# A change to a kernel

A Trainium2 kernel in raw Bass. Each change is traced through the code before it is run; then its result is given, and at the end why.

## The inputs

From the reference program:

~~~python
D_MODEL = 2048
BATCH = 1
SEQ = 256
DEPTH = 2
N_MIXERS = 2
PLE_DIM = 256
CONV_K = 31
FFN_CONV_K = 3
D_FF = 5632
DIFF_HEAD_DIM = 128
DIFF_HEADS = D_MODEL // (2 * DIFF_HEAD_DIM)
Q_BLOCK = 128
N_CONV_LAYERS = (DEPTH + 1) // 2
N_ATTN_LAYERS = DEPTH // 2
RMS_EPS = 1e-6
LN_EPS = 1e-5
MASK_VALUE = -1e30
kernel_name = "hybrid_conformer_conv_diff_attn_convffn"
_drawn_inputs = setup_inputs
def setup_inputs(seed: int = 0) -> dict:
    key = jax.random.key(seed)
    ks = jax.random.split(key, 32)
    D, F, dh = D_MODEL, D_FF, DIFF_HEAD_DIM
    na, nb = N_CONV_LAYERS, N_ATTN_LAYERS
    nrm = lambda k, shape, s: jax.random.normal(k, shape, jnp.float32) * s
    gain = lambda k, shape: 1.0 + 0.05 * jax.random.normal(k, shape, jnp.float32)
    return {
        "x": nrm(ks[0], (BATCH, SEQ, D), 1.0),
        "p": nrm(ks[1], (DEPTH, BATCH, SEQ, PLE_DIM), 1.0),
        "pre_mix_g": gain(ks[2], (DEPTH, D)),
        "post_mix_g": gain(ks[3], (DEPTH, D)),
        "conv_w_pw1": nrm(ks[4], (na, D, 2 * D), D ** -0.5),
        "conv_b_pw1": nrm(ks[5], (na, 2 * D), 0.02),
        "conv_w_dw": nrm(ks[6], (na, CONV_K, D), CONV_K ** -0.5),
        "conv_b_dw": nrm(ks[7], (na, D), 0.02),
        "conv_ln_g": gain(ks[8], (na, D)),
        "conv_ln_b": nrm(ks[9], (na, D), 0.02),
        "conv_w_pw2": nrm(ks[10], (na, D, D), D ** -0.5),
        "conv_b_pw2": nrm(ks[11], (na, D), 0.02),
        "attn_w_qkv": nrm(ks[12], (nb, D, 3 * D), D ** -0.5),
        "attn_lambda_q1": nrm(ks[13], (nb, dh), 0.1),
        "attn_lambda_k1": nrm(ks[14], (nb, dh), 0.1),
        "attn_lambda_q2": nrm(ks[15], (nb, dh), 0.1),
        "attn_lambda_k2": nrm(ks[16], (nb, dh), 0.1),
        "attn_subln_g": gain(ks[17], (nb, 2 * dh)),
        "attn_w_o": nrm(ks[18], (nb, D, D), D ** -0.5),
        "pre_ffn_g": gain(ks[19], (DEPTH, D)),
        "post_ffn_g": gain(ks[20], (DEPTH, D)),
        "ffn_w_in": nrm(ks[21], (DEPTH, D, 2 * F), D ** -0.5),
        "ffn_w_dw": nrm(ks[22], (DEPTH, FFN_CONV_K, 2 * F), FFN_CONV_K ** -0.5),
        "ffn_w_out": nrm(ks[23], (DEPTH, F, D), F ** -0.5),
        "ple_pre_g": gain(ks[24], (DEPTH, D)),
        "ple_w_gate": nrm(ks[25], (DEPTH, D, D), D ** -0.5),
        "ple_b_gate": nrm(ks[26], (DEPTH, D), 0.02),
        "ple_w_proj": nrm(ks[27], (DEPTH, PLE_DIM, D), PLE_DIM ** -0.5),
        "ple_post_g": gain(ks[28], (DEPTH, D)),
    }
def setup_inputs(seed=0):
    import zlib
    import numpy as np
    out = dict(_drawn_inputs(seed))
    spreads = {}
    factors = {'attn_lambda_q1': 64.0,
     'attn_lambda_k1': 54.752,
     'attn_subln_g': 2.691,
     'ple_pre_g': 4.48,
     'ple_b_gate': 24.143,
     'attn_lambda_q2': 6.281,
     'attn_lambda_k2': 6.853}
    for name, (base, spread) in spreads.items():
        noise = np.random.default_rng([zlib.crc32(name.encode()), seed]).standard_normal(out[name].shape)
        drawn = base * np.exp(spread * noise) if base else spread * noise
        out[name] = __import__('jax').numpy.asarray(drawn.astype(out[name].dtype))
    for name, factor in factors.items():
        out[name] = (out[name] * factor).astype(out[name].dtype)
    return out
~~~

## The kernel

This version passes the check below. Parts that the changes do not touch are left out, as marked.

~~~python
import math
from contextlib import ExitStack
import concourse.bass as bass
from concourse import mybir
F32 = mybir.dt.float32
F32R = mybir.dt.float32r
ALU = mybir.AluOpType
ACT = mybir.ActivationFunctionType
AX_X = mybir.AxisListType.X
P = 128
RING = 4
UNIT_KT = 2
UNIT_N = 512
PAIR_N = UNIT_N // 2
RMS_EPS = 1e-6
LN_EPS = 1e-5
MASK = -1e30
class Tally:
    def __init__(self, sem):
        self.sem, self.n, self.loop = sem, 0, None
    def mark(self, ins):
        ins.then_inc(self.sem, 1)
        self.n += 1
    def value(self):
        return self.n if self.loop is None else self.loop[0] * self.loop[1] + self.n
    def enter(self, i, per):
        self.loop = (i, per, self.n)
    def leave(self, count):
        _, per, start = self.loop
        assert self.n - start == per, (self.n - start, per)
        self.n, self.loop = start + per * count, None
def plus(i, per, k):
    return k if i is None else i * per + k
def trunk(nc, t, out):
    D = t["x"].shape[2]
    T = t["x"].shape[1]
    FF = t["ffn_w_out"].shape[1]
    DEPTH = t["p"].shape[0]
    PLE = t["p"].shape[3]
    CK = t["conv_w_dw"].shape[1]
    FK = t["ffn_w_dw"].shape[1]
    DH = t["attn_lambda_q1"].shape[1]
    HEADS = D // (2 * DH)
    KT = D // P
    FT = FF // P
    HALVES = T // P
    NC = D // UNIT_N
    UPC = KT // UNIT_KT
    FUPC = FT // UNIT_KT
    PIECES = NC * HALVES
# ... lines 51 to 56 left out
    place, UNITS = {}, 0
# ... lines 58 to 61 left out
        place[name] = UNITS
# ... lines 63 to 71 left out
    ADD = {"mix0": 0, "ffn0": 1, "ple0": 2, "mix1": 3, "ffn1": 4, "ple1": 5}
    LEFT = {"mix0": 0, "ln": 1, "ffn0": 2, "ple0": 3, "mix1": 4, "attn": 5, "ffn1": 6, "ple1": 7}
# ... lines 74 to 92 left out
    ident = sb("ident", [P, P])
    ones = sb("ones", [P, P])
    p_rows = sb("p_rows", [P, HALVES, PLE])
    p_x = sb("p_x", [P, PLE // P, 2, T], F32R)
    stat = sb("stat", [P, HALVES, NC])
    hstat = sb("hstat", [P, HALVES, NC])
    ssum = sb("ssum", [P, HALVES])
    meansq = sb("meansq", [P, HALVES])
    rstd = sb("rstd", [P, HALVES])
    rstd_all = sb("rstd_all", [P, T])
# ... lines 103 to 121 left out
    for layer in range(DEPTH):
# ... lines 123 to 132 left out
    arena = top[0]
    SLOT = 4096
    top[0] += 4 * FT * 2 * T
    def tenant(at, name, shape, dt=F32):
        assert at % 32 == 0
        return nc.alloc_sbuf_tensor_at(name, shape, dt, offset=at)
# ... lines 139 to 142 left out
    gain = tenant(work, "gain", [P, D])
# ... lines 144 to 151 left out
    v_conv = tenant(arena + 5 * SLOT, "v_conv", [P, KT, T])
    glu = tenant(arena + 9 * SLOT, "glu", [P, 4, T])
    glu_gate = tenant(arena + 10 * SLOT, "glu_gate", [P, 2, T])
    wconv = tenant(arena + 11 * SLOT, "wconv", [P, n_of["conv"]])
    diag = tenant(arena + 11 * SLOT + SLOT // 2, "diag", [P, 2, P])
    tap_diag = tenant(arena + 12 * SLOT, "tap_diag", [P, 2, 2, PE_TAPS, P])
    last_diag = tenant(arena + 17 * SLOT, "last_diag", [P, 2, PE_TAPS_LAST - PE_TAPS, P])
# ... lines 159 to 165 stand in the diff
    v_sb = tenant(arena + 8 * SLOT, "v_sb", [P, HALVES, D])
    w_t = tenant(arena + 12 * SLOT, "w_t", [P, HEADS, 3, P])
    lam_rows = tenant(arena + 12 * SLOT, "lam_rows", [P, 4, P])
    score = tenant(arena + 15 * SLOT, "score", [P, 2, 2, T])
    probs = tenant(arena + 21 * SLOT, "probs", [P, 2, T])
    wts = tenant(arena + 21 * SLOT + SLOT // 2, "wts", [P, 2, T])
    assert top[0] <= nc.sbuf_usable_end, (top[0], nc.sbuf_usable_end)
    ctx = ExitStack()
    with ctx:
        def sem(name):
            return ctx.enter_context(nc.semaphore(name))
        ps = ctx.enter_context(nc.psum_tensor("ps", [P, 8, UNIT_N], F32))
        tiles = ps[:].rearrange("p b (k t) -> p (b k) t", t=T)
# ... lines 179 to 182 left out
        units_used = sem("units_used")
# ... lines 184 to 195 left out
        var_ready = sem("var_ready")
        rstd_ready = sem("rstd_ready")
        hn_ready = sem("hn_ready")
        turned = sem("turned")
        x_hi = sem("x_hi")
        x_ready = sem("x_ready")
        rstd_all_ready = sem("rstd_all_ready")
        p_turned = sem("p_turned")
        p_hi = sem("p_hi")
        p_ready = sem("p_ready")
        stats_done = sem("stats_done")
# ... lines 207 to 239 left out
        pv_done = sem("pv_done")
        o_copied = sem("o_copied")
        ostats_done = sem("ostats_done")
        lam_sums = sem("lam_sums")
# ... lines 244 to 249 stand in the diff
            return u + 1
        def is_split(u):
            return u + RING + 1
        def raw_free(u):
            return u + 1
        def piece(n):
            c, half = divmod(n, HALVES)
            return c, half, slice(UNIT_N * c, UNIT_N * (c + 1))
        def wait_chunk(engine, name, c, half, units):
            if half == 0:
                engine.wait_ge(half_made, c + (made_before[name] + 1))
            else:
                engine.wait_ge(units_used, units)
# ... lines 263 to 279 left out
        def _(sp):
# ... lines 281 to 284 left out
            def token_stage(name, w, units, chunks_per_loop=1):
                wv = w.rearrange("(k p) n -> p k n", p=P)
                with sp.Fori(0, w.shape[1] // (UNIT_N * chunks_per_loop)) as i:
                    for n in range(chunks_per_loop * units):
                        cc, j = divmod(n, units)
                        u = place[name] + n
                        columns = bass.ds(i * (chunks_per_loop * UNIT_N) + cc * UNIT_N, UNIT_N)
# ... lines 292 to 309 left out
            for c in range(NC):
                columns = slice(UNIT_N * c, UNIT_N * (c + 1))
# ... lines 312 to 329 left out
            for n in range(PIECES):
                c, half, columns = piece(n)
# ... lines 332 to 335 left out
        def _(pool):
# ... lines 337 to 362 left out
            for layer in range(DEPTH):
# ... lines 364 to 381 left out
                pool.wait_ge(h_updated, PIECES * (ADD[f"ffn{layer}"] + 1))
# ... lines 383 to 390 left out
        def _(act):
            act.sem_inc(stats_done, 1)
            act.sem_inc(hstats_done, 1)
            def split(i, per, first, n):
                for u in range(first, first + n):
                    act.wait_ge(landed[u % RING], plus(i, 32 * per // RING, 32 * (u // RING + 1)))
                    act.wait_ge(units_used, plus(i, per, slot_free(u)))
                    nc.scalar.copy(w_hi[:, u % RING], raw[:, u % RING]).then_inc(hi_split, 1)
# ... lines 399 to 403 left out
            def col(name, k=0):
                return cols[:, bass.ds(k + col_at[name], 1)]
            def h_squares(norm, add=None, pieces=range(PIECES)):
                for n in pieces:
                    c, half, columns = piece(n)
                    if add is None:
                        act.wait_ge(x_landed[c], 16)
                    else:
                        act.wait_ge(h_updated, PIECES * ADD[add] + n + 1)
                    act.wait_ge(hstats_done, PIECES * HNORM[norm] + n + 1)
                    nc.scalar.activation(h_sink[:], h[:, half, columns], ACT.Square,
                                         accum_out=hstat[:, half, c:c + 1]).then_inc(hstats_done, 1)
            def x_high(left, scale, kts=range(KT)):
# ... lines 417 to 423 stand in the diff
                    act.wait_ge(stats_done, k + (half + 1))
# ... lines 425 to 439 stand in the diff
                dst = {"cols": cols, "conv": wconv}[of]
                nc.scalar.copy(dst[:, start:start + rows], ps[:, 4 + g // 4, P * (g % 4):P * (g % 4) + rows]).then_inc(cols_ready, 1)
            act.wait_ge(cols_ready, len(groups))
            split(None, 0, 0, 1)
            x_high("mix0", lambda kt: col("pre_mix_g", kt), range(KT // 2))
            split(None, 0, 1, RING - 1)
            x_high("mix0", lambda kt: col("pre_mix_g", kt), range(KT // 2, KT))
            def glu_chunk(i, c, s, last):
# ... lines 448 to 451 left out
                for k in range(RING):
                    split(i, per, first + 2 * RING + k, 1)
                    while n < 2 * taps * (k + 1) // RING:
                        q, tap = divmod(n, taps)
                        ins = nc.scalar.activation(diagonal_tap(s, q, tap), ident[:], ACT.Copy,
                                                   scale=wconv[:, bass.ds(c * 2 + (q + tap * KT), 1)])
                        n += 1
                ins.then_inc(diags_made, 1)
                act.wait_ge(units_used, plus(i, per, used(first + UPC)))
# ... lines 461 to 479 left out
            nc.scalar.copy(var_all[:], ps[:, 5, 0:T]).then_inc(var_copied, 1)
            for g in range(KT // 2):
                act.wait_ge(scaled, g + 1)
                for kt in range(2 * g, 2 * g + 2):
                    nc.scalar.activation(v_conv[:, kt], v_conv[:, kt], ACT.Silu, bias=col("conv_ln_b", kt),
                                         scale=col("conv_ln_g", kt)).then_inc(silu_ln, 1)
# ... lines 486 to 502 left out
            for layer in range(DEPTH):
                if layer == 1:
# ... lines 505 to 534 left out
                    def copy_v(c):
                        act.wait_ge(units_used, used(place["v"] + UPC * (c + 1)))
# ... lines 537 to 560 left out
                    x_high("attn", head_gain, range(0, 4))
                    for b in range(BLOCKS - BPC, BLOCKS):
                        o_squares(b)
                    x_high("attn", head_gain, range(4, 12))
                    split(None, 0, place["wo"] + RING, 2)
                    x_high("attn", head_gain, range(12, KT))
# ... lines 567 to 573 stand in the diff
                    def ahead(k):
                        split(i, per, first + UPC + RING + k, 1)
                    split(i, per, first + 2 * RING, RING)
                    act.wait_ge(units_used, plus(i, per, used(first + UPC)))
                    act.wait_ge(mid_ready, c + (layer * CH_FFN + 1))
                    nc.scalar.copy(ext[:, :, FK - 1:], ps[:, 4 * s:4 * s + 4, T:2 * T]).then_inc(low_copied, 1)
                    ahead(0)
                    act.wait_ge(set_free, c + (sets_before[f"up{layer}"] + 3))
                    for f in range(4):
                        ins = nc.scalar.activation(acc[:, f], ext[:, f, 0:T], ACT.Copy,
                                                   scale=col(f"ffn_tap{layer}0", c * 2 + (f if f < 2 else FT + f - 2)))
# ... lines 585 to 590 left out
                    nc.scalar.copy(mid[:, bass.ds(c * 2, 2), 0], prod[:]).then_inc(mid_hi, 1)
# ... lines 592 to 595 left out
                def down_chunk(i, c, cc, last):
                    per, first = 2 * FUPC, place[f"down{layer}"] + FUPC * (c if i is None else cc)
                    split(i, per, first + 2 * RING, FUPC - RING - 1)
                    y_squares(c * HALVES + PIECES * ADD[f"ffn{layer}"], lambda half: ps[:, c * HALVES + half], c,
                              lambda half: wait_chunk(act, f"down{layer}", c, half, plus(i, per, used(first + FUPC))))
# ... lines 601 to 611 left out
                def squares(c):
                    y_squares(c * HALVES + PIECES * ADD[f"ple{layer}"],
                              lambda half: z[:, half, bass.ds(c * UNIT_N, UNIT_N)], c,
                              lambda half: act.wait_ge(z_done, c * HALVES + (PIECES * layer + half + 1)))
                def project(c):
                    act.wait_ge(units_used, used(place[f"proj{layer}"] + c + 1))
                    b = (2 * c + 2) % (2 * NC)
                    nc.scalar.copy(z[:, :, UNIT_N * c:UNIT_N * (c + 1)], ps[:, b:b + 2]).then_inc(proj_ready, 1)
                def gate(i, c, tail=0):
# ... lines 621 to 631 left out
                last = layer + 1 == DEPTH
# ... lines 633 to 637 left out
        def _(dve):
# ... lines 639 to 642 left out
            step = Tally(dve_step)
            stats = [0]
            def split(i, per, first, n):
                for u in range(first, first + n):
                    dve.wait_ge(hi_split, plus(i, per, u + 1))
                    dve.wait_ge(units_used, plus(i, per, slot_free(u)))
                    nc.vector.tensor_tensor(w_lo[:, u % RING], raw[:, u % RING], w_hi[:, u % RING].bitcast(F32),
                                            ALU.subtract).then_inc(split_done, 1)
# ... lines 651 to 655 left out
            def col(name, k=0):
                return cols[:, bass.ds(k + col_at[name], 1)]
            def inverse_root(partial, count):
                stats[0] += 1
                step.mark(nc.vector.tensor_reduce(ssum[:], partial[:], AX_X, ALU.add))
                dve.wait_ge(dve_step, step.value())
                nc.vector.tensor_scalar(meansq[:], ssum[:], 1.0 / count, RMS_EPS, ALU.mult, ALU.add).then_inc(var_ready, 1)
            def h_rows(norm):
                dve.wait_ge(hstats_done, PIECES * (HNORM[norm] + 1) + 1)
                inverse_root(hstat, D)
                dve.wait_ge(rstd_ready, stats[0])
                for n in range(PIECES):
                    _, half, columns = piece(n)
                    nc.vector.tensor_scalar(hn[:, half, columns], h[:, half, columns], rstd[:, half:half + 1], None,
# ... lines 670 to 703 stand in the diff
                    nc.vector.tensor_scalar(diag[:, half], ident[:], source(half), None, ALU.mult).then_inc(diag_ready, 1)
            def rstd_diagonals():
                diagonals(lambda half: rstd[:, half:half + 1])
            rstd_tiles = rstd_all[:].unsqueeze(1).to_broadcast([P, 4, T])
            def add_bias(c, made, product, dst, scale=None):
                for half in range(HALVES):
                    made(half)
                    rows = bias[:, bass.ds(c * UNIT_N, UNIT_N)]
                    if scale is None:
                        ins = nc.vector.tensor_tensor(dst(half), product(half), rows, ALU.add)
# ... lines 714 to 721 stand in the diff
            dve.wait_ge(cols_ready, len(groups))
            x_low("mix0", lambda kt: col("pre_mix_g", kt), range(KT // 2))
            split(None, 0, 1, RING - 1)
            x_low("mix0", lambda kt: col("pre_mix_g", kt), range(KT // 2, KT))
            nc.vector.tensor_scalar(lam[:, 6:8], cols[:, col_at["attn_subln_g"]:col_at["attn_subln_g"] + 2],
                                    1.0 - LAMBDA_INIT, None, ALU.mult).then_inc(pads_clear, 1)
            def glu_chunk(i, c, s, last):
# ... lines 729 to 731 left out
                nc.vector.tensor_tensor(glu[:], ps[:, 4 * s:4 * s + 4, 0:T], glu[:], ALU.add).then_inc(glu_added, 1)
                dve.wait_ge(gates_ready, c + 1)
                nc.vector.tensor_tensor(u_ext[:, bass.ds(c * 2, 2), PAD:], glu[:, 0:2], glu_gate[:],
                                        ALU.mult).then_inc(glu_done, 1)
                dve.wait_ge(glu_done, c + 2)
                made = [None, None]
                for tap in range(taps_of_pe(last), CK):
                    for q in range(2):
                        kt = c * 2 + q
                        if made[q] is not None:
                            dve.wait_ge(dve_step, made[q])
# ... lines 743 to 746 left out
                        else:
                            ins = nc.vector.scalar_tensor_tensor(
# ... lines 749 to 756 left out
                dve.wait_ge(dve_step, made[1])
                both = v_conv[:, bass.ds(c * 2, 2)]
                nc.vector.tensor_tensor(both, ps[:, 4 * s:4 * s + 2, 0:T], both, ALU.add).then_inc(set_free, 1)
# ... lines 760 to 769 left out
            for g in range(KT // 2):
                part = v_conv[:, 2 * g:2 * g + 2]
                nc.vector.tensor_tensor(part, part, mean, ALU.subtract).then_inc(centered, 1)
            dve.wait_ge(var_turned, 1)
            stats[0] += 1
            nc.vector.tensor_scalar(meansq[:], ps[:, 6:8, 0:1].rearrange("p a b -> p (a b)"), LN_EPS, None,
                                    ALU.add).then_inc(var_ready, 1)
            dve.wait_ge(rstd_ready, stats[0])
            diagonals(lambda half: rstd[:, half:half + 1])
            dve.wait_ge(spread, 1)
            scale = ps[:, 3, 0:T].unsqueeze(1).to_broadcast([P, 2, T])
            for g in range(KT // 2 + 2):
                if g < KT // 2:
                    part = v_conv[:, 2 * g:2 * g + 2]
                    nc.vector.tensor_tensor(part, part, scale, ALU.mult).then_inc(scaled, 1)
                if g >= 2:
                    tiles_of = slice(2 * (g - 2), 2 * (g - 2) + 2)
                    dve.wait_ge(x_hi, KT * LEFT["ln"] + 2 * (g - 1))
                    nc.vector.tensor_tensor(x[:, tiles_of, 1], v_conv[:, tiles_of], x[:, tiles_of, 0].bitcast(F32),
                                            ALU.subtract).then_inc(x_ready, 2)
            def token_stage(name, add, biases=False, done=0):
                dve.wait_ge(gain_landed, 16 * (ADD[add] + 1))
                if biases:
                    dve.wait_ge(bias_landed, 16)
                def post(i, c):
                    bank = lambda half: ps[:, c * HALVES + half]
                    if biases:
                        end = place[name] + UPC * (1 if i is not None else c + 1)
                        add_bias(c, lambda half: wait_chunk(dve, name, c, half, plus(i, UPC, used(end))), bank, bank)
                    times_gain(c * HALVES + PIECES * ADD[add], c, bank, i is None and c == NC - 1)
                if done:
                    chunk(None, place[name], lambda: post(None, 0), done=done)
                peeled = int(done > 0)
                with dve.Fori(0, NC - 1 - peeled) as i:
                    step.enter(i, HALVES)
                    chunk(i, place[name] + UPC * peeled, lambda: post(i, i + 1 if peeled else i))
# ... lines 806 to 815 stand in the diff
                        split(i, per, first + 2 * RING, RING)
                        dve.wait_ge(low_copied, c + (sets_before["qk"] + 1))
                        step.mark(nc.vector.tensor_tensor(qk[:, c], ps[:, 4 * s:4 * s + 4, 0:T], qk[:, c], ALU.add))
                        if not last:
                            split(i, per, first + UPC + RING, 1)
                        dve.wait_ge(dve_step, step.value())
                        nc.vector.tensor_tensor(qk[:, c], qk[:, c], rstd_tiles, ALU.mult).then_inc(set_free, 1)
                        if not last:
                            split(i, per, first + UPC + RING + 1, RING - 1)
                    dve.wait_ge(rstd_all_ready, 2)
# ... lines 826 to 831 left out
                    for k in range(2):
                        nc.vector.tensor_tensor_reduce(lam_rows[:, 2 * k], lam_rows[:, 2 * k], lam_rows[:, 2 * k + 1], 1.0, 0.0,
                                                       ALU.mult, ALU.add, lam[:, k:k + 1]).then_inc(lam_sums, 1)
# ... lines 835 to 837 left out
                    dve.wait_ge(dve_step, step.value())
                    step.mark(nc.vector.tensor_scalar(lam[:, 5:6], lam[:, 4:5], -LAMBDA_INIT, None, ALU.add))
                    qk_chunk(None, CH_QK - 1, 1, True)
                    def maxima(a):
# ... lines 842 to 847 left out
                        dve.wait_ge(dve_step, step.value())
                        step.mark(nc.vector.tensor_reduce(nmax[:, b], score[:, b, :, 0:n], AX_X, ALU.max))
                        dve.wait_ge(dve_step, step.value())
                        nc.vector.tensor_scalar(nmax[:, b], nmax[:, b], -1.0, None, ALU.mult).then_inc(max_ready, 1)
                    def weights(a):
# ... lines 853 to 855 left out
                        dve.wait_ge(dve_step, step.value())
# ... lines 857 to 860 left out
                        dve.wait_ge(dve_step, step.value())
                        nc.vector.scalar_tensor_tensor(wts[:, b, 0:n], probs[:, 1, 0:n], coef[:, b, 1:2], wts[:, b, 0:n],
                                                       ALU.mult, ALU.add).then_inc(wts_ready, 1)
# ... lines 864 to 868 left out
                    def head_means(c):
# ... lines 870 to 872 left out
                        nc.vector.tensor_scalar(omean[:, mine], ostat[:, mine], 1.0 / (2 * DH), RMS_EPS, ALU.mult, ALU.add).then_inc(var_ready, 1)
                    def head_norm(c):
                        dve.wait_ge(rstd_ready, stats[0])
                        dve.wait_ge(o_copied, BPC * (c + 1))
                        for half in range(HALVES):
                            part = hn[:, half, UNIT_N * c:UNIT_N * (c + 1)].rearrange("p (a e) -> p a e", e=2 * DH)
                            nc.vector.tensor_tensor(part, part, orstd[:, 2 * c:2 * c + 2, half].unsqueeze(2).to_broadcast([P, 2, 2 * DH]),
                                                    ALU.mult).then_inc(hn_ready, 1)
# ... lines 881 to 900 left out
                    x_low("attn", head_gain, range(0, 4))
                    head_means(NC - 1)
                    x_low("attn", head_gain, range(4, 8))
                    head_norm(NC - 1)
                    x_low("attn", head_gain, range(8, 12))
# ... lines 906 to 916 stand in the diff
                    number = c + (layer * CH_FFN + 1)
                    def ahead(k):
                        split(i, per, first + UPC + RING + k, 1)
                    def taps(tap):
                        for f in range(4):
                            ins = nc.vector.scalar_tensor_tensor(
# ... lines 923 to 927 left out
                    dve.wait_ge(low_copied, c + (sets_before[f"up{layer}"] + 1))
                    part = ext[:, :, FK - 1:]
                    step.mark(nc.vector.tensor_tensor(part, ps[:, 4 * s:4 * s + 4, 0:T], part, ALU.add))
                    dve.wait_ge(dve_step, step.value())
                    nc.vector.tensor_tensor(part, part, rstd_tiles, ALU.mult).then_inc(set_free, 1)
# ... lines 933 to 935 left out
                    dve.wait_ge(dve_step, step.value())
# ... lines 937 to 939 left out
                    nc.vector.tensor_tensor(prod[:], sil[:], acc[:, 2:4], ALU.mult).then_inc(prod_done, 1)
# ... lines 941 to 945 left out
                dve.wait_ge(rstd_all_ready, (1, 3)[layer])
                with dve.Fori(0, CH_FFN // 2) as i:
                    step.enter(i, 4)
                    for s in range(2):
                        up_chunk(i, i * 2 + s, s)
# ... lines 951 to 969 stand in the diff
                            wait_chunk(dve, f"gate{layer}", 0, half, used(place[f"gate{layer}"] + UPC))
                        else:
                            end = place[f"gates{layer}"] + UPC * (c if i is None else 1)
                            wait_chunk(dve, f"gates{layer}", c - 1, half, plus(i, UPC, used(end)))
                    if i is not None or c:
                        dve.wait_ge(z_done, c * HALVES + PIECES * layer)
                    add_bias(c, made, lambda half: ps[:, c * HALVES + half], lambda half: sig[:, half],
                             lambda half: rstd[:, half:half + 1])
                    dve.wait_ge(proj_ready, NC * layer + (NC if i is not None or c else 1))
                    for half in range(HALVES):
                        dve.wait_ge(sig_done, c * HALVES + (PIECES * layer + half + 1))
                        part = z[:, half, bass.ds(c * UNIT_N, UNIT_N)]
                        nc.vector.tensor_tensor(part, part, sig[:, half], ALU.mult).then_inc(z_done, 1)
                    times_gain(c * HALVES + PIECES * ADD[f"ple{layer}"], c,
                               lambda half: z[:, half, bass.ds(c * UNIT_N, UNIT_N)], i is None and c == NC - 1)
                last = layer + 1 == DEPTH
                dve.wait_ge(bias_landed, 16 * (layer + 2))
                dve.wait_ge(gain_landed, 16 * (ADD[f"ple{layer}"] + 1))
# ... lines 988 to 990 left out
                with dve.Fori(0, NC - 2) as i:
                    step.enter(i, HALVES)
                    chunk(i, place[f"gates{layer}"], lambda: gate_post(i, i + 1))
                    step.leave(NC - 2)
                if not last:
                    chunk(None, place[f"gates{layer}"] + UPC * (NC - 2), lambda: gate_post(None, NC - 1), True)
                else:
                    split(None, 0, place[f"gates{layer}"] + UPC * (NC - 2) + RING, UPC - RING)
# ... lines 999 to 1005 stand in the diff
            pe.sem_inc(pe_taps, 2)
            mm = nc.tensor.matmul
            def turn(n_before, chunks):
                for c in chunks:
                    pe.wait_ge(hn_ready, n_before + HALVES * (c + 1))
                    for half in range(HALVES):
                        for kt in range(4 * c, 4 * c + 4):
                            ins = nc.tensor.transpose(tiles[:, kt, P * half:P * (half + 1)], hn[:, half, P * kt:P * (kt + 1)], ident[:])
                    ins.then_inc(turned, HALVES)
            def turn_h(add, chunks):
                for c in chunks:
                    for n in range(4 * HALVES):
                        half, kt = (0, n) if n < 4 else (1, n - 4)
                        kt += 4 * c
                        if n == 0:
# ... lines 1021 to 1028 stand in the diff
                    ins = mm(ps[:, bank, P * half:P * (half + 1)], ones[:], diag[:, half], start=True, stop=True)
                ins.then_inc(spread, 1)
            def feature_chunk(i, per, name, s, c, left, n, between=None):
                def product(j, blocks):
                    u = place[name] + n * UPC + j
                    pe.wait_ge(split_done, plus(i, per, is_split(u)))
                    for q in range(UNIT_KT):
                        kt = UNIT_KT * j + q
                        for f in blocks:
                            columns = slice(P * f, P * (f + 1))
                            mm(ps[:, 4 * s + f], w_hi[:, u % RING, q, columns], x[:, kt].rearrange("p a t -> p (a t)"),
                               start=kt == 0, stop=False)
                            ins = mm(ps[:, 4 * s + f, 0:T], w_lo[:, u % RING, q, columns], x[:, kt, 0],
                                     start=False, stop=kt == KT - 1)
# ... lines 1043 to 1056 stand in the diff
            def feature_stage(name, left, chunks, between):
                feature_chunk(None, 0, name, 0, 0, left, 0, between)
                with pe.Fori(0, chunks // 2 - 1) as i:
                    for n in (1, 2):
                        feature_chunk(i, 2 * UPC, name, n % 2, i * 2 + n, left, n)
                feature_chunk(None, 0, name, 1, chunks - 1, left, chunks - 1)
            def token_unit(u, bank, kts, operand, start, stop):
                for half in range(HALVES):
                    for q, kt in enumerate(kts):
                        hi, lo = (operand[:, kt, a, P * half:P * (half + 1)] for a in range(2))
                        first, last = start and q == 0, stop and q == UNIT_KT - 1
# ... lines 1068 to 1072 left out
                ins.then_inc(units_used, 1)
            def token_chunk(i, first, bank, left=None, between=lambda j: None, start_with=4):
                for j in range(UPC):
                    u = first + j
                    if left is not None:
                        pe.wait_ge(x_ready, KT * LEFT[left] + max(2 * j + 2, start_with))
# ... lines 1079 to 1087 left out
            for g, (_, rows, _, _) in enumerate(groups):
                nc.tensor.transpose(ps[:, 4 + g // 4, P * (g % 4):P * (g % 4) + rows], const_rows[0:rows, g],
                                    ident[0:rows, 0:rows]).then_inc(cols_turned, 1)
# ... lines 1091 to 1126 left out
            for half in range(HALVES):
                ins = nc.tensor.transpose(ps[:, 6 + half, 0:P], var_all[:, P * half:P * (half + 1)], ident[:])
            ins.then_inc(var_turned, 1)
            spread_statistic(3, 1)
# ... lines 1131 to 1142 stand in the diff
                    def v_units(units):
                        for n in units:
                            c, j = divmod(n, UPC)
                            if j == 0 and c >= 2:
# ... lines 1147 to 1156 left out
                    pe.wait_ge(set_free, sets_before["qk"] + CH_QK + 1)
                    for a in range(STEPS):
                        v_units(range(V_POS[a] - V_NEW[a], V_POS[a]))
                        if a == 0:
                            pe.wait_ge(set_free, sets_before["qk"] + CH_QK + 2)
# ... lines 1162 to 1192 left out
                    def rest_of_o(j):
                        if j == 1:
                            pe.wait_ge(o_copied, BLOCKS)
                            turn(PIECES, range(2, 3))
                        if j == 3:
                            turn(PIECES, range(3, 4))
# ... lines 1199 to 1217 stand in the diff
                feature_stage(f"up{layer}", f"ffn{layer}", CH_FFN, embedding_rows)
                with pe.Fori(0, NC // 2) as i:
                    for cc in range(2):
                        for j in range(FUPC):
                            u = place[f"down{layer}"] + cc * FUPC + j
                            if cc == 0:
# ... lines 1224 to 1232 stand in the diff
                    if c == NC - 1:
                        pe.wait_ge(biased, HALVES * NC * (layer + 1) + HALVES)
                    token_unit(u, lambda half: ps[:, (2 * c + 2) % (2 * NC) + half], (0, 1), p_x, True, True)
                pe.wait_ge(proj_ready, NC * layer + NC - 1)
# ... lines 1237 to 1256 left out
~~~

## The check

Each version is built for the chip and then run in the instruction-level simulator with its race detector on. The run must end, and the outputs must be finite and agree with the reference within bounds. A version can fail by a data race, a semaphore race, a deadlock, NaN or inf, wrong values, a read of memory that it has not written, or a refusal by the build. The simulator fills memory that was never written with NaN and refuses most reads of bytes that still belong to an earlier tile.

## Change 1, to the kernel above

~~~diff
--- before.py
+++ after.py
@@ -159,7 +159,7 @@
     inv_d = tenant(arena + 10 * SLOT + SLOT // 2, "inv_d", [P, P])
     var_all = tenant(arena + 10 * SLOT + SLOT // 2 + 4 * P, "var_all", [P, T])
     sq_ln = tenant(arena + 16 * SLOT, "sq_ln", [P, KT, T])
-    z = tenant(arena, "z", [P, HALVES, D])
+    z = y = tenant(arena, "z", [P, HALVES, D])
     sig = tenant(arena + 9 * SLOT, "sig", [P, HALVES, UNIT_N])
     bias = tenant(arena + 14 * SLOT, "bias", [P, D])
     qk = tenant(arena, "qk", [P, HEADS, 4, T])
@@ -244,6 +244,8 @@
         lam_exps = sem("lam_exps")
         dve_step = sem("dve_step")
         out_stored = sem("out_stored")
+        def turned_at(left, kt):
+            return kt if left in ("mix0", "attn") else KT // 2 + kt % (KT // 2)
         def used(u):
             return u + RING
         def slot_free(u):
@@ -417,7 +419,7 @@
                 for kt in kts:
                     if kt % 4 == 0:
                         act.wait_ge(turned, PIECES * (LEFT[left] - (LEFT[left] > LEFT["ln"])) + kt // 2 + 2)
-                    nc.scalar.activation(x[:, kt, 0], tiles[:, kt], ACT.Copy, scale=scale(kt)).then_inc(x_hi, 1)
+                    nc.scalar.activation(x[:, kt, 0], tiles[:, turned_at(left, kt)], ACT.Copy, scale=scale(kt)).then_inc(x_hi, 1)
             def y_squares(k, source, c, made):
                 for half in range(HALVES):
                     made(half)
@@ -425,15 +427,21 @@
                     nc.scalar.activation(y_sink[:], source(half), ACT.Square,
                                          accum_out=stat[:, half, bass.ds(c, 1)]).then_inc(stats_done, 1)
             def new_h(add, left, scale, first):
-                x_high(left, scale, range(KT // 2))
-                h_squares(left, add, range(PIECES // 2))
-                x_high(left, scale, range(KT // 2, KT))
-                split(None, 0, first + RING, 2)
-                h_squares(left, add, range(PIECES // 2, PIECES))
-                split(None, 0, first + RING + 2, 2)
+                x_high(left, scale, range(0, 4))
+                h_squares(left, add, range(0, 2))
+                x_high(left, scale, range(4, 8))
+                split(None, 0, first + RING, 1)
+                h_squares(left, add, range(2, 3))
+                x_high(left, scale, range(8, 12))
+                split(None, 0, first + RING + 1, 1)
+                h_squares(left, add, range(3, 4))
+                x_high(left, scale, range(12, KT))
+                split(None, 0, first + RING + 2, 1)
+                h_squares(left, add, range(4, PIECES))
+                split(None, 0, first + RING + 3, 1)
             def keep_rstd(n):
                 act.wait_ge(spread, n)
-                nc.scalar.copy(rstd_all[:], ps[:, 6, 0:T]).then_inc(rstd_all_ready, 1)
+                nc.scalar.copy(rstd_all[:], ps[:, 5, 0:T]).then_inc(rstd_all_ready, 1)
             h_squares("mix0")
             for g, (_, rows, of, start) in enumerate(groups):
                 act.wait_ge(cols_turned, min(g // 4 * 4 + 4, len(groups)))
@@ -567,7 +575,7 @@
                     token_stage("wo", "mix1", done=2)
                 new_h(f"mix{layer}", f"ffn{layer}", lambda kt: col("pre_ffn_g", layer * KT + kt), place[f"up{layer}"])
                 act.wait_ge(p_turned, layer + 1)
-                nc.scalar.copy(p_x[:, :, 0], tiles[:, 14:16]).then_inc(p_hi, 1)
+                nc.scalar.copy(p_x[:, :, 0], tiles[:, 8:10]).then_inc(p_hi, 1)
                 keep_rstd((2, 4)[layer])
                 def up_chunk(i, c, s):
                     per, first = 2 * UPC, place[f"up{layer}"] + UPC * s
@@ -670,34 +678,51 @@
                                             ALU.mult).then_inc(hn_ready, 1)
             def x_low(left, scale, kts=range(KT)):
                 for kt in kts:
-                    if kt % 2 == 0:
-                        dve.wait_ge(x_hi, KT * LEFT[left] + kt + 2)
-                    nc.vector.scalar_tensor_tensor(x[:, kt, 1], tiles[:, kt], scale(kt), x[:, kt, 0].bitcast(F32),
+                    dve.wait_ge(x_hi, KT * LEFT[left] + kt + 1)
+                    nc.vector.scalar_tensor_tensor(x[:, kt, 1], tiles[:, turned_at(left, kt)], scale(kt), x[:, kt, 0].bitcast(F32),
                                                    ALU.mult, ALU.subtract).then_inc(x_ready, 1)
+            def y_rows(c, half):
+                return y[:, half, bass.ds(c * UNIT_N, UNIT_N)]
             def times_gain(k, c, piece_of, last=False):
                 for half in range(HALVES):
+                    if last and half == 0:
+                        dve.wait_ge(stats_done, k + 1)
+                        step.mark(nc.vector.tensor_reduce(ssum[:], stat[:, :, 0:NC - 1], AX_X, ALU.add))
+                        dve.wait_ge(dve_step, step.value())
+                        step.mark(nc.vector.tensor_scalar(ssum[:], ssum[:], 1.0 / D, RMS_EPS, ALU.mult, ALU.add))
                     dve.wait_ge(stats_done, k + (half + 2))
                     if last and half == HALVES - 1:
-                        inverse_root(stat, D)
-                    part = piece_of(half)
-                    step.mark(nc.vector.tensor_tensor(part, part, gain[:, bass.ds(c * UNIT_N, UNIT_N)], ALU.mult))
-            def residual(source, pieces):
+                        stats[0] += 1
+                        dve.wait_ge(dve_step, step.value())
+                        nc.vector.scalar_tensor_tensor(meansq[:], stat[:, :, NC - 1], 1.0 / D, ssum[:],
+                                                       ALU.mult, ALU.add).then_inc(var_ready, 1)
+                    step.mark(nc.vector.tensor_tensor(y_rows(c, half), piece_of(half), gain[:, bass.ds(c * UNIT_N, UNIT_N)], ALU.mult))
+            def residual(pieces):
                 for n in pieces:
-                    c, half, columns = piece(n)
-                    nc.vector.scalar_tensor_tensor(h[:, half, columns], source(c, half), rstd[:, half:half + 1],
+                    _, half, columns = piece(n)
+                    nc.vector.scalar_tensor_tensor(h[:, half, columns], y[:, half, columns], rstd[:, half:half + 1],
                                                    h[:, half, columns], ALU.mult, ALU.add).then_inc(h_updated, 1)
-            def new_h(source, left, scale, first):
+            def new_h(left, scale, first):
                 dve.wait_ge(dve_step, step.value())
                 dve.wait_ge(rstd_ready, stats[0])
-                residual(source, range(PIECES // 2))
-                x_low(left, scale, range(KT // 2))
+                residual(range(0, 2))
+                x_low(left, scale, range(0, 1))
+                residual(range(2, 3))
+                x_low(left, scale, range(1, 3))
+                residual(range(3, 4))
+                x_low(left, scale, range(3, 4))
                 split(None, 0, first + RING - 1, 1)
-                residual(source, range(PIECES // 2, PIECES))
-                x_low(left, scale, range(KT // 2, KT))
-                split(None, 0, first + RING, 2)
+                residual(range(4, 6))
+                x_low(left, scale, range(4, 8))
+                split(None, 0, first + RING, 1)
+                residual(range(6, PIECES))
+                x_low(left, scale, range(8, 12))
+                split(None, 0, first + RING + 1, 1)
+                x_low(left, scale, range(12, KT))
+                split(None, 0, first + RING + 2, 1)
                 dve.wait_ge(hstats_done, PIECES * (HNORM[left] + 1) + 1)
                 inverse_root(hstat, D)
-                split(None, 0, first + RING + 2, 2)
+                split(None, 0, first + RING + 3, 1)
                 dve.wait_ge(rstd_ready, stats[0])
             def diagonals(source):
                 for half in range(HALVES):
@@ -714,8 +739,6 @@
                     else:
                         ins = nc.vector.scalar_tensor_tensor(dst(half), product(half), scale(half), rows, ALU.mult, ALU.add)
                     ins.then_inc(biased, 1)
-            def banks(c, half):
-                return ps[:, 2 * c + half]
             nc.vector.memset(u_ext[:, :, 0:PAD], 0.0).then_inc(pads_clear, 1)
             h_rows("mix0")
             split(None, 0, 0, 1)
@@ -806,10 +829,9 @@
                     step.leave(NC - 1 - peeled)
                 chunk(None, place[name] + UPC * (NC - 1), lambda: post(None, NC - 1), True)
             token_stage("pw2", "mix0", biases=True)
-            z_pieces = lambda c, half: z[:, half, UNIT_N * c:UNIT_N * (c + 1)]
             for layer in range(DEPTH):
                 if layer == 1:
-                    new_h(z_pieces, "mix1", lambda kt: col("pre_mix_g", KT + kt), place["qk"])
+                    new_h("mix1", lambda kt: col("pre_mix_g", KT + kt), place["qk"])
                     rstd_diagonals()
                     def qk_chunk(i, c, s, last):
                         per, first = 2 * UPC, place["qk"] + UPC * (c if i is None else s)
@@ -906,11 +928,11 @@
                     split(None, 0, place["wo"] + RING, 2)
                     x_low("attn", head_gain, range(12, KT))
                     token_stage("wo", "mix1", done=2)
-                new_h(banks, f"ffn{layer}", lambda kt: col("pre_ffn_g", layer * KT + kt), place[f"up{layer}"])
+                new_h(f"ffn{layer}", lambda kt: col("pre_ffn_g", layer * KT + kt), place[f"up{layer}"])
                 rstd_diagonals()
                 nc.vector.memset(ext[:, :, 0:FK - 1], 0.0).then_inc(pads_clear, 1)
                 dve.wait_ge(p_hi, layer + 1)
-                nc.vector.tensor_tensor(p_x[:, :, 1], tiles[:, 14:16], p_x[:, :, 0].bitcast(F32),
+                nc.vector.tensor_tensor(p_x[:, :, 1], tiles[:, 8:10], p_x[:, :, 0].bitcast(F32),
                                         ALU.subtract).then_inc(p_ready, 1)
                 def up_chunk(i, c, s):
                     per, first = 2 * UPC, place[f"up{layer}"] + UPC * s
@@ -951,19 +973,23 @@
                     step.leave(CH_FFN // 2)
                 def down_chunk(i, c, cc, last):
                     per, first = 2 * FUPC, place[f"down{layer}"] + FUPC * (c if i is None else cc)
-                    split(i, per, first + 2 * RING, FUPC - RING - 1)
-                    times_gain(c * HALVES + PIECES * ADD[f"ffn{layer}"], c, lambda half: ps[:, c * HALVES + half], last)
-                    if not last:
-                        split(i, per, first + FUPC + RING - 1, 1 + RING)
+                    if last:
+                        split(i, per, first + 2 * RING, 2 * UNIT_KT)
+                        dve.wait_ge(units_used, used(first + 2 * UNIT_KT))
+                        for earlier in range(NC - 1):
+                            times_gain(earlier * HALVES + PIECES * ADD[f"ffn{layer}"], earlier,
+                                       lambda half: ps[:, earlier * HALVES + half])
+                        split(i, per, first + 2 * RING + 2 * UNIT_KT, FUPC - RING - 1 - 2 * UNIT_KT)
+                        times_gain(c * HALVES + PIECES * ADD[f"ffn{layer}"], c, lambda half: ps[:, c * HALVES + half], True)
+                    else:
+                        split(i, per, first + 2 * RING, FUPC)
                 dve.wait_ge(gain_landed, 16 * (ADD[f"ffn{layer}"] + 1))
                 with dve.Fori(0, NC // 2 - 1) as i:
-                    step.enter(i, 2 * HALVES)
                     for cc in range(2):
                         down_chunk(i, i * 2 + cc, cc, False)
-                    step.leave(NC // 2 - 1)
                 down_chunk(None, NC - 2, 0, False)
                 down_chunk(None, NC - 1, 1, True)
-                new_h(banks, f"ple{layer}", lambda kt: col("ple_pre_g", layer * KT + kt), place[f"gate{layer}"])
+                new_h(f"ple{layer}", lambda kt: col("ple_pre_g", layer * KT + kt), place[f"gate{layer}"])
                 def gate_post(i, c):
                     def made(half):
                         if i is None and not c:
@@ -999,7 +1025,7 @@
                     gate_post(None, NC - 1)
                     dve.wait_ge(dve_step, step.value())
                     dve.wait_ge(rstd_ready, stats[0])
-                    residual(z_pieces, range(PIECES))
+                    residual(range(PIECES))
         @block.tensor
         def _(pe):
             pe.sem_inc(units_used, RING)
@@ -1021,8 +1047,13 @@
                             pe.wait_ge(h_updated, PIECES * ADD[add] + HALVES * c + 1)
                         if n == 2:
                             pe.wait_ge(h_updated, PIECES * ADD[add] + HALVES * (c + 1))
-                        ins = nc.tensor.transpose(tiles[:, kt, P * half:P * (half + 1)], h[:, half, P * kt:P * (kt + 1)], ident[:])
+                        ins = nc.tensor.transpose(tiles[:, turned_at("", kt), P * half:P * (half + 1)], h[:, half, P * kt:P * (kt + 1)], ident[:])
                     ins.then_inc(turned, HALVES)
+            def turn_rest(add, left, j):
+                if j == 2:
+                    pe.wait_ge(x_ready, KT * LEFT[left] + KT // 2)
+                if j < NC - 1:
+                    turn_h(add, range(j + 1, j + 2))
             def spread_statistic(bank, n):
                 pe.wait_ge(diag_ready, 2 * n)
                 for half in range(HALVES):
@@ -1043,14 +1074,14 @@
                     return ins
                 pe.wait_ge(set_free, c + (sets_before[name] + 1))
                 early = 0
-                if i is None and n == 0:
+                if i is None and n == 0 and left == "mix0":
                     early = 2
                     pe.wait_ge(x_ready, KT * LEFT[left] + 4)
                     for j in range(early):
                         product(j, (0, 1))
                 for j in range(UPC):
                     if i is None and n == 0:
-                        pe.wait_ge(x_ready, KT * LEFT[left] + max(2 * j + 2, KT // 2))
+                        pe.wait_ge(x_ready, KT * LEFT[left] + max(2 * j + 2, KT // 2 if early else 0))
                     product(j, (2, 3) if j < early else (0, 1, 2, 3)).then_inc(units_used, 1)
                     if between is not None:
                         between(j)
@@ -1131,12 +1162,11 @@
             token_stage("pw2", "ln", 2)
             for layer in range(DEPTH):
                 if layer == 1:
-                    turn_h("ple0", range(NC // 2))
+                    turn_h("ple0", range(1))
                     def between_qk(j):
-                        if j == 1:
-                            turn_h("ple0", range(NC // 2, NC))
+                        turn_rest("ple0", "mix1", j)
                         if j == 5:
-                            spread_statistic(6, 3)
+                            spread_statistic(5, 3)
                         if j == UPC - 1:
                             pe.wait_ge(rstd_all_ready, 2)
                     feature_stage("qk", "mix1", CH_QK, between_qk)
@@ -1199,19 +1229,18 @@
                     token_chunk(None, place["wo"], lambda half: ps[:, half], "attn", rest_of_o)
                     with pe.Fori(0, NC - 1) as i:
                         token_chunk(i, place["wo"] + UPC, lambda half: ps[:, (i + 1) * HALVES + half])
-                turn_h(f"mix{layer}", range(NC // 2))
+                turn_h(f"mix{layer}", range(1))
                 def embedding_rows(j):
-                    if j == 1:
-                        turn_h(f"mix{layer}", range(NC // 2, NC))
-                    if j == 4:
+                    turn_rest(f"mix{layer}", f"ffn{layer}", j)
+                    if j == 5:
                         pe.wait_ge(p_landed, 16 * (layer + 1))
                         for k in range(PLE // P):
                             for half in range(HALVES):
-                                ins = nc.tensor.transpose(tiles[:, 14 + k, P * half:P * (half + 1)],
+                                ins = nc.tensor.transpose(tiles[:, 8 + k, P * half:P * (half + 1)],
                                                           p_rows[:, half, P * k:P * (k + 1)], ident[:])
                         ins.then_inc(p_turned, 1)
-                    if j == 5:
-                        spread_statistic(6, (2, 4)[layer])
+                    if j == 6:
+                        spread_statistic(5, (2, 4)[layer])
                     if j == UPC - 1:
                         pe.wait_ge(p_ready, layer + 1)
                         pe.wait_ge(rstd_all_ready, (1, 3)[layer])
@@ -1224,9 +1253,9 @@
                                 pe.wait_ge(mid_ready, CH_FFN * layer + j + 2)
                             pe.wait_ge(split_done, i * (2 * FUPC) + is_split(u))
                             token_unit(u, lambda half: ps[:, i * 4 + (2 * cc + half)], (2 * j, 2 * j + 1), mid, j == 0, j == FUPC - 1)
-                turn_h(f"ffn{layer}", range(NC // 2))
+                turn_h(f"ffn{layer}", range(1))
                 token_chunk(None, place[f"gate{layer}"], lambda half: ps[:, half], f"ple{layer}",
-                            lambda j: turn_h(f"ffn{layer}", range(NC // 2, NC)) if j == 1 else None)
+                            lambda j: turn_rest(f"ffn{layer}", f"ple{layer}", j), 2)
                 for c in range(NC):
                     u = place[f"proj{layer}"] + c
                     pe.wait_ge(split_done, is_split(u))
~~~

### Trace

1. Hunks in order:
 - `z = y = tenant(arena, ...)`: a second name for the 16384 bytes at arena+0.
 - `turned_at`: kt itself for mix0/attn, else 8 + kt%8 (tiles 8..15, banks 4..7).
 - ACT `x_high` reads `turned_at`; ACT `new_h` is cut finer; `keep_rstd` reads bank 5; `p_hi` reads tiles 8:10.
 - DVE `x_low` waits `x_hi` at kt+1; `times_gain` writes `y` and sums `stat` in two parts; `residual` reads `y`; DVE `new_h` is cut finer; `banks` and `z_pieces` go.
 - DVE `down_chunk`: gains of chunks 0..2 move into the last chunk, step marks leave the loop.
 - PE: `turn_h` targets banks 4..7, `turn_rest` is new, `early` is for mix0 only, p rows go to tiles 8,9, the spread goes to bank 5, gate starts at `x_ready` 2.

2. `y` against `mid`. `mid` is indexed by 44 tiles of 2*256 floats, 2048 B each; if it starts at the arena, `y` covers its tiles 0..7. The last down chunk has first = place+66. `dve.wait_ge(units_used, used(first + 2 * UNIT_KT))` asks for units j=0..3 of that chunk; unit j reads tiles 2j and 2j+1, so tiles 0..7 have had their last read. Closed by that wait.

3. `y` against the other tenants. In pw2 the lower slots precede `v_conv` at slot 5, so conv data may be there; PE's conv reads precede the pw2 units whose squares `times_gain` awaits. In wo, `qk` takes slots 0..7; PE's score reads precede the wo units. Next writers after `residual`: ACT `project` writes `z` after proj units, ACT writes `qk` after qk units, and ACT writes `mid` after up units. All three follow `turn_h` of chunk 3, which waits `h_updated` PIECES*ADD+8, the last residual. Closed by the `h_updated` waits.

4. Split counts. A down chunk formerly took first+8..first+24, then first+25..first+29: 22 units. Now `split(i, per, first + 2 * RING, FUPC)` is the same 22. The last chunk takes 4 (first+8..+11) and 13 (first+12..+24), 17 as before. `new_h` continues at place+3, then +4, +5, +6, +7 on DVE, with ACT at +4..+7 singly. Equal totals.

5. Statistics. For c=3, k = 6+8*ADD; `stats_done` starts at 1, so k+1 means chunks 0..2 are squared, and `stat[:, :, 0:NC - 1]` is complete. ACT may then write column 3, other bytes. The last half waits k+3 and forms stat3/D + (sum/D + eps), with `dve_step` awaited before `ssum` is read. One `var_ready` per normalization, and `stats[0]` rises once. Correct. Loop tallies: token and gates loops still mark 2 per trip; the down loop marks none and its `enter` is gone. The wait before `residual` covers all marks.

6. Does the down order block? Split of first+11 waits `slot_free` first+12, meaning unit first+7 is done, so the new wait is already met. Earlier gains need squares of chunk 2 only, which ACT finishes before its chunk-3 work. No cycle.

7. `new_h` by hand for ffn. DVE residual 0,1 gives `h_updated` 2; PE turns chunk 0 into banks 4,5, `turned` +2; ACT x_high 0..3. DVE x_low 0, residual 2, x_low 1,2, residual 3, x_low 3. PE product(0) needs `x_ready` 2 and a unit already split; then chunk 1 (banks 6,7) needs `h_updated` 4. DVE splits place+3, residual 4,5, x_low 4..7 after ACT's x_high(4,8). PE product(1) needs `x_ready` 4, then chunk 2 needs `h_updated` 6. ACT's split of place+4 needs unit 0, of place+5 unit 1. DVE residual 6,7, x_low 8..11. PE product(2), `x_ready` 8, `h_updated` 8, chunk 3. ACT's place+6 needs unit 2, place+7 unit 3; product(3) needs place+3, already split. DVE's last splits follow ACT's. Every wait has an earlier producer; no deadlock.

8. Reuse of banks 4..7. Chunk 2 overwrites banks 4,5 after `x_ready` 4, so kt 0..3 are read by both engines (x_low follows x_high). Chunk 3 overwrites 6,7 after the explicit `KT // 2`. The p rows at j=5 take tiles 8,9 (kt 8,9), with product(5) having waited 12. The spread takes bank 5 (kt 10,11) at j=6, or j=5 for qk, also after 12. j=7 waits `p_ready` and `rstd_all_ready`, and product(7) waited 16, before banks 4..7 take the next set. Closed. Old y values in these banks: all gains precede the first residual, hence the first turn.

9. Gate. `token_chunk` uses banks 0,1; its wait on max(2j+2, 2) stands at the top of each trip, so chunk 2 at j=1 sees 4 or more. The remaining lines of `token_chunk` are left out, but that wait precedes them. Proj banks 2..7 follow `x_ready` 16.

10. mix0 in `feature_chunk`: early=2 retains `KT // 2`; others use 2j+2. For attn and mix0 `turned_at` is the identity, matching `turn`. Consistent.

11. `x_low` at kt+1. Tiles kt even and kt+1 share a bank. The former wait of kt+2 at even kt kept ACT one bank ahead. Now DVE may read tile 8 while ACT's x_high(1) reads tile 9, both in bank 4. Are these ordered? Nothing orders them. No byte is written by either, so no data can change hands wrongly; but the Trainium skill's PSUM page says ScalarE and VectorE reading one bank × quadrant at once raise a collision on the chip, reads against reads included. Whether the simulator's detector counts two reads of different bytes as a conflict is not shown. This stays open as the one real hazard.

12. Operand legality. `y_rows` is SBUF, one PSUM input at most in each instruction; `scalar_tensor_tensor` takes [P,2] from `stat` and `ssum`, both SBUF. `residual` has lost its PSUM operand. The closure over `earlier` is called inside its own trip. Nothing to refuse.

13. Weighing. Values, waits, ring counts and buffer lifetimes all close; the riskiest new data access, `y` over `mid`, is closed by `units_used` at used(first+4). The only remaining fault is the read-read sharing of a bank in step 11; a detector that flags it would report a bank conflict on the first `x_low`. As no data dependence is broken, the forecast is a pass with that reservation.

Verdict before the run: it passes the check (chance of passing: 66 in 100).

### Result

The version failed with a data race.

~~~text
PsumBankConflict: PSUM bank conflict (core 0): DVE READ(ps) and the earlier Activation READ(ps) both use PSUM bank 0, partitions 0-31, and nothing orders them: the earlier instruction is Activation instruction #23 and engine DVE is only synchronized with Activation instructions through #22.
Prior Instruction I-2538 : ACT Activation out=[dt.float32r@x_50_set+512:[[8192, 128], [1, 256]]] in=[dt.float32@ps_set+256:[[4096, 128], [1, 256]], 0, dt.float32@cols_72_set+1:[[706, 128], [1, 1]], 0] func=ActivationFunctionType.Copy  update:S[x_hi]++1
Current Instruction I-5392 : DVE TensorScalarPtr wait:S[x_hi]>=1 out=[dt.float32r@x_50_set+256:[[8192, 128], [1, 256]]] in=[dt.float32@ps_set:[[4096, 128], [1, 256]], dt.float32@cols_72_set:[[706, 128], [1, 1]], dt.float32@x_50_set:[[8192, 128], [1, 256]]] op0=AluOpType.mult reverse0=False op1=AluOpType.subtract reverse1=False apply_transpose=False is_tensor_scalar_addr=False is_scalar_tensor_tensor=True is_tensor_tensor_scan=False negate_second_output=False  update:S[x_ready]++1
~~~

## Trying a fix

Step 11 found this fault. The message shows it already in mix0: ACT reads `ps_set+256`, tile 1, while DVE's `x_low` of tile 0 waits only for `x_hi` 1, Activation #22. #23 is unordered in bank 0. The even-`kt` wait must cover both tiles.

~~~diff
--- before.py
+++ after.py
@@ -679,5 +679,6 @@
             def x_low(left, scale, kts=range(KT)):
                 for kt in kts:
-                    dve.wait_ge(x_hi, KT * LEFT[left] + kt + 1)
+                    if kt % 2 == 0:
+                        dve.wait_ge(x_hi, KT * LEFT[left] + kt + 2)
                     nc.vector.scalar_tensor_tensor(x[:, kt, 1], tiles[:, turned_at(left, kt)], scale(kt), x[:, kt, 0].bitcast(F32),
                                                    ALU.mult, ALU.subtract).then_inc(x_ready, 1)
~~~

Each bank holds an even tile and the next, and `turned_at` keeps parity, so both ACT reads finish before DVE enters the bank. The odd start in `range(1, 3)` is safe: `kt` 0 already waited for 2. ACT produces four `x_hi` counts per turned chunk without needing DVE in between, so no cycle appears. No count changes. The remaining risk is a second conflict hidden behind this early one, in the finer `new_h` order or left-out lines. Chance of passing: 85 in 100.

The patched version passed the check.

The run confirms that the even-`kt` wait removes the conflict and that none was hidden behind it; the patched version was not run on a chip. The patch cures the fault: DVE enters a bank only after ACT has read both of its tiles. It gives up one part of the change, DVE starting on a bank's first tile while ACT reads its second. The finer order of `new_h` and the move to banks 4..7 stay.

## Why change 1 failed

Two engines may not use one PSUM bank and quadrant with nothing ordering them, reads included. The Trainium skill's PSUM page states this, and the check enforces it. Before the change, `if kt % 2 == 0:` with its wait for `kt + 2` protected these lines, since one bank holds two tiles.

A chip would be harmed where the reads overlap: the page reports that a ScalarE read against a VectorE read raises `PSUM_COLLISION`, with mostly wrong data.

The trace in hindsight. Step 11 reached the cause and cited the rule that reads against reads collide. It then left open whether the check counts two reads of different bytes, and step 13 forecast a pass because "no data dependence is broken". The result shows that the check counts such reads as a data race; the cited rule, which makes no exception for different bytes, should have decided. Step 11's "no data can change hands wrongly" is also false for a chip, since the same page says that colliding readers mostly get wrong data.

Step 13 was right that a detector which flags the sharing would report it on the first `x_low`. That is the `x_low("mix0", ...)` after `dve.wait_ge(cols_ready, len(groups))`, which comes before any `new_h`.

The patched version passed with the rest of the change in place, so the other parts that the trace closed were not at fault under this check.

To carry over. When a wait between two engines' accesses to PSUM is loosened, list which tiles share a bank for every caller. Treat two unordered accesses by different engines to one bank and quadrant as a failure, even where both are reads and touch different bytes.
